# A change to a kernel

A Trainium2 kernel in raw Bass. Each change is traced through the code before it is run; then its result is given, and at the end why.

## The inputs

From the reference program:

~~~python
D_MODEL = 1024
BATCH = 1
SEQ = 512
DEPTH = 1
D_MIX = D_MODEL
ATTN_HEAD_DIM = 64
ATTN_HEADS = (D_MIX // 2) // ATTN_HEAD_DIM
ATTN_KV_HEADS = 2
ATTN_WIDTH = ATTN_HEADS * ATTN_HEAD_DIM
ATTN_KV_WIDTH = ATTN_KV_HEADS * ATTN_HEAD_DIM
WINDOW = 128
BLOCK = 128
ROPE_THETA = 10000.0
GLA_HEADS = 4
GLA_WIDTH = D_MIX - ATTN_WIDTH
GLA_DV = GLA_WIDTH // GLA_HEADS
GLA_DK = GLA_DV // 2
GLA_QK_WIDTH = GLA_HEADS * GLA_DK
GLA_GATE_RANK = 16
GLA_GATE_TAU = 16.0
GLA_CHUNK = 64
D_FF = 2816
PLE_DIM = 256
EPS = 1e-6
IN_SIZES = (ATTN_WIDTH, ATTN_KV_WIDTH, ATTN_KV_WIDTH,
            GLA_QK_WIDTH, GLA_QK_WIDTH, GLA_WIDTH, GLA_GATE_RANK, GLA_WIDTH)
D_IN = sum(IN_SIZES)
DEPTH_2 = 2
MEM_LEN = 256
BLOCK_Q = 128
CONV_W = 3
CONV_CH = D_MODEL // 2
DIFF_HEADS = 4
DIFF_HEAD_DIM = 64
DIFF_V_DIM = 2 * DIFF_HEAD_DIM
DIFF_QK = DIFF_HEADS * 2 * DIFF_HEAD_DIM
DIFF_WIDTH = DIFF_HEADS * DIFF_V_DIM
EVEN_IN = 3 * CONV_CH + 2 * DIFF_QK + DIFF_WIDTH
SB_HEADS = 16
def setup_inputs(seed=0):
    out = dict(first_inputs(seed))
    for name, value in second_inputs(seed + 1).items():
        if name != "x":
            out[name + "_2"] = value
    return out
def setup_inputs(seed=0):
    import zlib
    import numpy as np
    out = dict(_drawn_inputs(seed))
    spreads = {}
    factors = {'q_norm': 8.0,
     'k_norm': 7.386,
     'attn_sinks': 8.0,
     'ple_gate_norm': 4.704,
     'norm_xattn_2': 8.0,
     'norm_mem_2': 8.0,
     'norm_ffn_2': 3.997,
     'even_q_gain_2': 7.149,
     'even_k_gain_2': 7.4,
     'even_subln_2': 6.174,
     'x_q_gain_2': 8.0,
     'x_k_gain_2': 8.0}
    for name, (base, spread) in spreads.items():
        noise = np.random.default_rng([zlib.crc32(name.encode()), seed]).standard_normal(out[name].shape)
        drawn = base * np.exp(spread * noise) if base else spread * noise
        out[name] = __import__('jax').numpy.asarray(drawn.astype(out[name].dtype))
    for name, factor in factors.items():
        out[name] = (out[name] * factor).astype(out[name].dtype)
    return out
~~~

## The kernel

This version passes the check below. Parts that the changes do not touch are left out, as marked.

~~~python
from contextlib import ExitStack
import concourse.bass as bass
import numpy as np
from concourse import mybir
P = 128
SEQ = 512
D = 1024
KT = D // P
DFF = 2816
FT = DFF // P
EPS = 1e-6
NEG = -1e30
TILES = 16
SLAB = TILES * P
NB = SEQ // P
# ... lines 16 to 23 left out
MLP_SLABS = sum(GROUPS) + DOWN * len(GROUPS)
MIX1_SLABS = 10
EVEN_SLABS = 12
ODD_SLABS = 12
# ... lines 28 to 30 left out
AT_MLP2 = AT_MIX1 + MIX1_SLABS + DOWN
AT_PLE = AT_MLP2 + MLP_SLABS
AT_EVEN = AT_PLE + 1 + DOWN
AT_CROSS0 = AT_EVEN + EVEN_SLABS + DOWN
AT_CONV0 = AT_CROSS0 + CROSS_SLABS + DOWN
AT_ODD = AT_CONV0 + MLP_SLABS
# ... lines 37 to 42 stand in the diff
LAM0 = 0.8 - 0.6
SLIDE_ITEMS = [(t, b) for t in range(4) for b in range(NB)]
# ... lines 45 to 50 stand in the diff
LEVELS = 7
def column_map(sizes):
    at, out = 0, {}
    for name, n in sizes:
        out[name] = at
        at += n
# ... lines 57 to 63 left out
class Signals:
    def __init__(self, eng):
        self.eng, self.sems, self.n, self.per, self.i = eng, {}, {}, {}, 0
    def done(self, sem):
        k = sem.name
        self.n[k] = self.n.get(k, 0) + 1
        self.eng.wait_ge(sem, self.i * self.per.get(k, 0) + self.n[k])
    def enter(self, i, per):
        self.i, self.per, self.start = i, {s.name: n for s, n in per.items()}, dict(self.n)
    def leave(self, turns):
        for k, n in self.n.items():
            begun = self.start.get(k, 0)
            assert n - begun == self.per.get(k, 0), k
            self.n[k] = begun + turns * (n - begun)
        self.i, self.per = 0, {}
def build(nc, wstream, gains, conv_w, lam_in, base, rope, later, gla_masks, alibi, gate_up,
          x_in, p_in, mem_in, out):
    ctx = ExitStack()
    with ctx:
        def sb(name, shape, dt=FP32, scope=ctx):
            return scope.enter_context(nc.sbuf_tensor(name, shape, dt))
# ... lines 85 to 92 stand in the diff
        w_raw = sb("w_raw", [P, 2, SLAB])
        w_hi = sb("w_hi", [P, 4, SLAB], FP32R)
        w_lo = sb("w_lo", [P, 4, SLAB], FP32R)
        cbase = sb("cbase", [P, 3, P])
        ident, ones, halves = cbase[:, 0, :], cbase[:, 1, :], cbase[:, 2, :]
        g_sb = sb("g_sb", [P, GAINS])
        stat = sb("stat", [P, 32])
        sq = sb("sq", [P, 2, SEQ])
# ... lines 101 to 162 left out
            with ExitStack() as t:
                cr_m = sb("cr_m", [P, KT, MEM], FP32, t)
            cr_s = sb("cr_s", [P, 2, 2, MEM], FP32, s)
            cr_pt = sb("cr_pt", [P, 2, 4 * P], FP32, s)
        with ExitStack() as s:
            od_q = sb("od_q", [P, KT, SEQ], FP32, s)
# ... lines 169 to 174 stand in the diff
        w_ready = sem("w_ready")
        slab_done = sem("slab_done")
        acc_free = sem("acc_free")
        x_landed = sem("x_landed")
        base_landed = sem("base_landed")
        gains_landed = sem("gains_landed")
# ... lines 181 to 196 left out
        v_step = sem("v_step")
        a_step = sem("a_step")
# ... lines 199 to 222 left out
        p_cut = sem("p_cut")
        emb_done = sem("emb_done")
        gate_scaled = sem("gate_scaled")
        gated = sem("gated")
        lam_sums = sem("lam_sums")
        lam_exps = sem("lam_exps")
# ... lines 229 to 239 stand in the diff
        aux = {k: sem("landed_" + k) for k in
               ["m1_c", "gup", "gl_mask", "p", "bias", "lam", "mem0", "mem1", "taps0", "taps1", "od_mask"]}
        out_written = sem("out_written")
        SS = 4
        def acc(c, j):
            return ps[:, 2 * (c % 2) + j, :]
# ... lines 246 to 254 left out
        def _(sp):
# ... lines 256 to 261 left out
            pairs = (SLABS - 2) // 2
            with sp.Fori(0, pairs) as i:
# ... lines 264 to 268 left out
            for s in range(2 + 2 * pairs, SLABS):
                sp.wait_ge(w_ready, s - 1)
                sp.dma_start(w_raw[:, s % 2, :], wstream[s]).then_inc(w_landed[s % 2], 16)
            sp.wait_ge(acc_free, SLABS + 2)
            sp.dma_start(out, x[:].rearrange("p k n -> p (k n)")).then_inc(out_written, 16)
            sp.wait_ge(out_written, 16)
        @block.gpsimd
        def _(pool):
# ... lines 277 to 289 stand in the diff
            mm_ = nc.tensor.matmul
            def start_slab(c, off=0):
                pe.wait_ge(w_ready, off + (c + 1))
                pe.wait_ge(acc_free, off + (c + 1))
            def to_features(c, off=0, hi=op_hi, lo=op_lo, kt=KT, cols=SEQ, wait=None):
                start_slab(c, off)
                for k in range(kt):
                    if wait is not None:
                        pe.wait_ge(wait[0], wait[1] + (k + 1))
                    for j in range(2):
                        o, w = acc(c, j)[:, 0:cols], slice((j * kt + k) * P, (j * kt + k + 1) * P)
                        mm_(o, w_hi[:, c % 4, w], hi[:, k, 0:cols], start=(k == 0), stop=False)
                        mm_(o, w_hi[:, c % 4, w], lo[:, k, 0:cols], start=False, stop=False)
                        mm = mm_(o, w_lo[:, c % 4, w], hi[:, k, 0:cols], start=False, stop=(k == kt - 1))
                mm.then_inc(slab_done, 1)
            def to_positions(c, hi=op_hi, lo=op_lo, rows=SEQ):
# ... lines 306 to 308 left out
                for r in range(rows // P):
                    o = acc_rows(c)[:, r, :]
                    for k in range(KT):
                        xh, xl = hi[:, k, r * P:(r + 1) * P], lo[:, k, r * P:(r + 1) * P]
                        mm_(o, xh, wh[:, k, :], start=(k == 0), stop=False)
                        mm_(o, xl, wh[:, k, :], start=False, stop=False)
                        mm = mm_(o, xh, wl[:, k, :], start=False, stop=(k == KT - 1))
                mm.then_inc(slab_done, 1)
            def sum_squares(tiles, mat=ones, cols=SEQ, bank=SS):
                if n["job"] >= 1:
                    pe.wait_ge(rs_ready, n["job"])
                for k in range(tiles):
                    pe.wait_ge(sq_ready, n["sq"] + 1)
                    mm_(ps[:, bank, 0:cols], mat, sq[:, n["sq"] % 2, 0:cols],
                        start=(k == 0), stop=(k == tiles - 1)).then_inc(sq_summed, 1)
                    n["sq"] += 1
                n["job"] += 1
            def sum_rows(cols=SEQ, columns=True):
# ... lines 327 to 332 left out
                mm = mm_(ps[:, SS, 0:cols], ones, sums[:, 0:cols], start=True, stop=True)
                if columns:
                    for b in range(cols // P):
                        mm = mm_(ps[:, 5, b:b + 1], sums[:, b * P:(b + 1) * P], ones[:, 0:1],
# ... lines 337 to 339 left out
            def mlp(at):
# ... lines 341 to 347 left out
                with pe.Fori(0, 2) as i:
# ... lines 349 to 361 left out
            def scores(it, parts, read):
                if it - n["it"] >= 2:
                    pe.wait_ge(read, it - 1)
                for j, (pairs, width) in enumerate(parts):
                    for a, (l, r) in enumerate(pairs):
                        mm = mm_(ps[:, 4 + 2 * (it % 2) + j, 0:width], l, r,
                                 start=(a == 0), stop=(a == len(pairs) - 1))
                mm.then_inc(s_ready, 1)
            def flips(it, blocks, bank):
# ... lines 371 to 373 left out
                for b, src in enumerate(blocks):
                    mm = nc.tensor.transpose(ps[:, bank + it % 2, b * P:(b + 1) * P], src, ident)
# ... lines 376 to 391 left out
            def rotate(tile, job):
# ... lines 393 to 395 left out
                mm_(ps[:, 5, :], m1_c[:, 2 * SEQ:2 * SEQ + P], tile, start=True, stop=True).then_inc(rot_ready, 1)
# ... lines 397 to 405 left out
            pe.wait_ge(aux["m1_c"], 16)
# ... lines 407 to 416 left out
            pe.wait_ge(aux["gup"], 16)
# ... lines 418 to 427 left out
            def slide_scores(t, b):
                lo = max(b - 1, 0) * P
# ... lines 430 to 538 left out
            def diff_out(it, h, b):
                if b == 0 and h >= 2:
                    pe.wait_ge(tile_ready, TILES_DIFF + h - 1)
                for a in range(b + 1):
                    mm = mm_(ps[:, 2 + h % 2, b * P:(b + 1) * P], ev_v[:, a, h * P:(h + 1) * P],
# ... lines 544 to 549 left out
            def cross(at, layer):
# ... lines 551 to 553 left out
                def project_keys(h):
# ... lines 555 to 558 left out
                    for k in range(KT):
                        if h == 0:
                            pe.wait_ge(mem_ready, KT * layer + k + 1)
                        for j in range(2):
                            o, w = ps[:, keys, j * MEM:(j + 1) * MEM], slice((j * KT + k) * P, (j * KT + k + 1) * P)
                            mm_(o, w_hi[:, c % 4, w], cr_mhi[:, k, :], start=(k == 0 and j == 0), stop=False,
                                skip_group_check=True)
                            mm_(o, w_hi[:, c % 4, w], cr_mlo[:, k, :], start=False, stop=False,
                                skip_group_check=True)
                            mm = mm_(o, w_lo[:, c % 4, w], cr_mhi[:, k, :], start=False, stop=(k == KT - 1),
                                     skip_group_check=True)
                    mm.then_inc(slab_done, 1)
                def project_values(h):
# ... lines 572 to 575 left out
                    for r in range(2):
                        o = ps[:, values, r * 256:(r + 1) * 256]
                        for k in range(KT):
                            xh, xl = cr_mhi[:, k, r * P:(r + 1) * P], cr_mlo[:, k, r * P:(r + 1) * P]
                            mm_(o, xh, wh[:, k, :], start=(k == 0), stop=False)
                            mm_(o, xl, wh[:, k, :], start=False, stop=False)
                            mm = mm_(o, xh, wl[:, k, :], start=False, stop=(k == KT - 1))
# ... lines 583 to 595 left out
                sum_squares(2, ones, MEM, keys)
                i0, N = n["it"], len(CROSS_ITEMS)
                for i in range(N + 2):
                    if i < N:
# ... lines 600 to 604 left out
                        for j in range(2):
                            at_q = slice((2 * half + j) * P, (2 * half + j + 1) * P)
                            for k in range(2):
                                mm = mm_(ps[:, 4 + i % 2, j * MEM:(j + 1) * MEM], cr_q[:, 2 * h + k, at_q],
                                         cr_k[:, 2 * h + k, :], start=(k == 0), stop=(k == 1))
                        mm.then_inc(s_ready, 1)
                        if half:
                            if h < 3:
                                sum_squares(2, ones, MEM, keys)
# ... lines 614 to 626 left out
                    if i >= 2:
# ... lines 628 to 632 left out
                        for d in range(2):
                            for a in range(2):
                                mm = mm_(ps[:, out_bank(h, d), half * 256:half * 256 + 256],
# ... lines 636 to 642 left out
            mlp(AT_CONV0)
            for d in range(8):
                to_features(AT_ODD + d, wait=(op_ready, n["op"]) if d == 0 else None)
                if d == 0:
                    sum_rows()
            for d in range(8, 12):
# ... lines 649 to 674 stand in the diff
                if h % 2 == 0 and t >= 2:
# ... lines 676 to 692 stand in the diff
        @block.scalar
        def _(act):
            done = Signals(act).done
            n = {"sq": 0, "job": 0, "tile": 0, "it": 0, "h": 0, "conv": 0, "summed": 0, "xsq": 0, "norm": 0}
            f_ = nc.scalar.activation
            def high(c, off=0, half=0):
                if c >= SLABS:
# ... lines 700 to 705 left out
                f_(w_hi[:, c % 4, :], w_raw[:, c % 2, :], ACT.Copy).then_inc(w_hi_ready, 1)
            def logs_and_exps():
                nc.scalar.preload_act_table_set("natural_log_exp_and_others")
            def load(name, dst, src):
                act.dma_start(dst, src).then_inc(aux[name], 16)
            def square(src):
                if n["sq"] >= 2:
                    act.wait_ge(sq_summed, n["sq"] - 1)
                f_(sq[:, n["sq"] % 2, 0:src.shape[1]], src, ACT.Square).then_inc(sq_ready, 1)
                n["sq"] += 1
            def square_made(src, slab=None):
# ... lines 717 to 721 left out
                square(src)
            def inverse_rms(size, cols=SEQ, tiles=1, bank=SS):
# ... lines 724 to 727 left out
                f_(rs[:, 0:cols], ps[:, bank, 0:cols], ACT.Ln, bias=gcol("eps"), scale=1.0 / size).then_inc(a_step, 1)
                done(a_step)
                f_(rs[:, 0:cols], rs[:, 0:cols], ACT.Exp, scale=-0.5).then_inc(rs_ready, 1)
                n["job"] += 1
            def square_sum(src):
                if n["xsq"] >= 2:
                    act.wait_ge(xsq_used, n["xsq"] - 1)
                f_(sq[:, n["xsq"] % 2, 0:src.shape[1]], src, ACT.Square).then_inc(xsq_ready, 1)
                n["xsq"] += 1
            def norm_x(name, at, early, update=None):
                def high_part(k):
                    f_(op_hi[:, k, :], x[:, k, :], ACT.Copy, scale=gcol(name, k)).then_inc(op_hi_ready, 1)
# ... lines 740 to 760 left out
            def inverse_rms_x(row=rs_x, columns=rs_col[:, 0:NB]):
# ... lines 762 to 766 left out
                for dst, src in pairs:
                    f_(dst, src, ACT.Ln, bias=gcol("eps"), scale=1.0 / D).then_inc(a_step, 1)
                    done(a_step)
                for dst, _ in pairs:
                    ins = f_(dst, dst, ACT.Exp, scale=-0.5)
                ins.then_inc(rs_x_ready, 1)
            def mlp(at, conv=False):
# ... lines 774 to 776 left out
                def finish_up(c, f, i):
                    if conv:
                        act.wait_ge(scaled_ready, 8 * i + (n["h"] + f + 1))
                        act.wait_ge(h_ready, 8 * i + (n["h"] + f))
                        for j in range(2):
# ... lines 782 to 784 left out
                            f_(conv_buf[:, j, :], u_buf[:, j, :], ACT.Copy, scale=tap).then_inc(tap_ready, 1)
                        act.wait_ge(conv_ready, 8 * i + (n["conv"] + f + 1))
                        f_(sil[:, c % 2, :], conv_buf[:, 0, :], ACT.Silu).then_inc(sil_ready, 1)
                    else:
                        act.wait_ge(scaled_ready, 8 * i + (n["h"] + f + 1))
                        f_(sil[:, c % 2, :], sil[:, c % 2, :], ACT.Silu).then_inc(sil_ready, 1)
# ... lines 791 to 796 left out
                with act.Fori(0, 2) as i:
# ... lines 798 to 807 left out
            def exponentials(it, s, width, scale=None, sinks=None):
                act.wait_ge(m_ready, it + 1)
                st = 16 * (it % 2)
                for j in range(2):
                    o = s[:, it % 2, j, 0:width]
                    ins = f_(o, o if scale is None else ps[:, 4 + 2 * (it % 2) + j, 0:width], ACT.Exp,
                             bias=stat[:, st + 2 + j:st + 3 + j], scale=scale or 1.0,
# ... lines 815 to 819 left out
            def copy_turned(it, pt, width, bank=0):
# ... lines 821 to 823 left out
                f_(pt[:, it % 2, 0:width], ps[:, bank + it % 2, 0:width], ACT.Copy).then_inc(pt_copied, 1)
# ... lines 825 to 861 left out
            f_(sp, m1_la[:].rearrange("p a n -> p (a n)"), ACT.Abs).then_inc(a_step, 1)
            done(a_step)
            f_(sp, sp, ACT.Exp, scale=-1.0).then_inc(a_step, 1)
            done(a_step)
            f_(sp, sp, ACT.Ln, bias=1.0).then_inc(soft_ready, 1)
# ... lines 867 to 874 left out
            f_(m1_gog[:], m1_gog[:], ACT.Silu).then_inc(silu_ready, 1)
# ... lines 876 to 878 left out
            for l in range(LEVELS + 2):
                act.wait_ge(gl_e_ready, l + 1)
                f_(gl_e[:], gl_e[:], ACT.Exp).then_inc(gl_x_ready, 1)
            act.wait_ge(gl_e_ready, LEVELS + 3)
            f_(gl_end[:], gl_end[:], ACT.Exp).then_inc(gl_x_ready, 1)
            act.wait_ge(gl_kt_ready, 1)
            for t in range(2):
                f_(gl_kn[:, t, 0:NB - 1, :], ps[:, 4 + t, 0:(NB - 1) * P].rearrange("p (b n) -> p b n", n=P),
                   ACT.Copy).then_inc(gl_kn_ready, 1)
# ... lines 888 to 901 left out
            def gate(d):
                for j in range(2):
                    act.wait_ge(gate_scaled, 2 * d + j + 1)
                    f_(pl_g[:, j, :], pl_g[:, j, :], ACT.Sigmoid).then_inc(gated, 1)
# ... lines 906 to 926 left out
            f_(stat[:, 12:14], stat[:, 12:14], ACT.Exp).then_inc(lam_exps, 1)
# ... lines 928 to 935 left out
            def cross(at, layer):
# ... lines 937 to 940 left out
                act.wait_ge(aux[f"mem{layer}"], 16)
                for k in range(KT):
                    if layer == 0:
                        square_sum(cr_m[:, k, :])
                    f_(cr_mhi[:, k, :], cr_m[:, k, :], ACT.Copy, scale=gcol(f"mem{layer}", k)
# ... lines 946 to 961 left out
                for i in range(N + 1):
                    if i < N:
# ... lines 964 to 966 left out
                        for j in range(2):
                            ins = f_(cr_s[:, it % 2, j, :], ps[:, 4 + i % 2, j * MEM:(j + 1) * MEM], ACT.Exp,
                                     bias=stat[:, st + 2 + j:st + 3 + j], scale=(2 * P) ** -0.5,
# ... lines 970 to 986 left out
            act.wait_ge(aux["taps0"], 16)
            mlp(AT_CONV0, True)
            norm_x("mix1", AT_ODD, True)
            load("od_mask", od_mask[:].rearrange("p a b -> p (a b)"), later)
            for d in range(12):
                high(AT_ODD + d + 3)
# ... lines 993 to 1019 stand in the diff
            norm_x("f1", AT_CONV1, False)
            load("taps1", cw[:].rearrange("p f a b -> p (f a b)"), conv_w[1])
            act.wait_ge(aux["taps1"], 16)
            mlp(AT_CONV1, True)
        @block.vector
        def _(dve):
# ... lines 1026 to 1030 left out
            def cut(src, hi, lo, signal):
                v.tensor_copy(hi, src).then_inc(v_step, 1)
                done(v_step)
                v.tensor_tensor(lo, src, hi.bitcast(FP32), ALU.subtract).then_inc(signal, 1)
                done(signal)
            def operand(k, src):
                cut(src, op_hi[:, k, :], op_lo[:, k, :], op_ready)
                n["op"] += 1
            def apply(dst, src, gain, cols=SEQ, last=True):
                dve.wait_ge(rs_ready, n["job"] + 1)
                ins = v.scalar_tensor_tensor(dst, src, gain, rs[:, 0:cols], ALU.mult, ALU.mult)
# ... lines 1042 to 1048 left out
            def low_part(name, k):
# ... lines 1050 to 1052 left out
                v.scalar_tensor_tensor(op_lo[:, k, :], x[:, k, :], gcol(name, k), op_hi[:, k, :].bitcast(FP32),
                                       ALU.mult, ALU.subtract).then_inc(op_ready, 1)
                done(op_ready)
            def add_squares(k, cols=SEQ):
                src = sq[:, n["xsq"] % 2, 0:cols]
                n["xsq"] += 1
                dve.wait_ge(xsq_ready, n["xsq"])
                if k == 0:
                    v.tensor_copy(sums[:, 0:cols], src).then_inc(xsq_used, 1)
                else:
                    v.tensor_tensor(sums[:, 0:cols], sums[:, 0:cols], src, ALU.add).then_inc(xsq_used, 1)
# ... lines 1064 to 1082 left out
            def onto_x(c, d, off=0, half=1.0):
                dve.wait_ge(slab_done, off + (c + 1))
                for j in range(2):
                    ins = v.scalar_tensor_tensor(x[:, 2 * d + j, :], acc(c, j), half, x[:, 2 * d + j, :],
                                                 ALU.mult, ALU.add)
# ... lines 1088 to 1093 left out
            def keep(c, dsts, scale=None):
                dve.wait_ge(slab_done, c + 1)
                for j, dst in enumerate(dsts):
                    rows = dst.shape[0]
                    if scale is None:
                        ins = v.tensor_tensor(dst, acc(c, j)[0:rows, :], rs_x[0:rows, :], ALU.mult)
                    else:
                        ins = v.scalar_tensor_tensor(dst, acc(c, j), scale, rs_x[:], ALU.mult, ALU.mult)
# ... lines 1102 to 1111 left out
            def update_and_norm(c, name, scale=1.0, early=False):
                for d in range(DOWN - 1):
                    onto_x(c + d, d, 0, scale)
                last = lambda: onto_x(c + DOWN - 1, DOWN - 1, 0, scale)
# ... lines 1116 to 1119 left out
            def mlp(at, name, conv=False, scale=0.5):
                def up(c, f, i):
                    dve.wait_ge(slab_done, 12 * i + (c + 1))
                    if conv:
# ... lines 1124 to 1127 left out
                        for j in range(2):
                            dve.wait_ge(tap_ready, 16 * i + (n["taps"] + 2 * f + j + 1))
                            buf, u = conv_buf[:, j, :], u_buf[:, j, :]
                            w1, w0 = (cw[:, bass.ds(8 * i + f, 1), j, t:t + 1].rearrange("p a b -> p (a b)")
                                      for t in (1, 0))
                            v.scalar_tensor_tensor(buf[:, 1:SEQ], u[:, 0:SEQ - 1], w1, buf[:, 1:SEQ],
                                                   ALU.mult, ALU.add).then_inc(v_step, 1)
                            done(v_step)
                            v.scalar_tensor_tensor(buf[:, 2:SEQ], u[:, 0:SEQ - 2], w0, buf[:, 2:SEQ],
                                                   ALU.mult, ALU.add).then_inc(v_step if j else conv_ready, 1)
# ... lines 1138 to 1151 left out
                    v.tensor_tensor(h_lo[:, slot, :], tmp[:], h_hi[:, slot, :].bitcast(FP32),
                                    ALU.subtract).then_inc(h_ready, 1)
# ... lines 1154 to 1171 left out
            def maxima(it, s, width, scale, bias=None, sinks=None):
# ... lines 1173 to 1175 left out
                if bias is not None:
                    if it - n["it"] >= 2:
                        dve.wait_ge(pt_ready, it - 1)
                    src = s[:, it % 2, :, 0:width]
                    for j in range(2):
                        v.scalar_tensor_tensor(src[:, j, :], raw[:, j, :], scale, bias,
                                               ALU.mult, ALU.add).then_inc(v_step, 1)
                        done(v_step)
                    scale = 1.0
                else:
                    if it - n["it"] >= 2:
                        dve.wait_ge(pt_ready, it - 1)
                    src = raw
                mx, negm = stat[:, st:st + 2], stat[:, st + 2:st + 4]
                v.tensor_reduce(mx, src, AX, ALU.max).then_inc(v_step, 1)
# ... lines 1191 to 1194 left out
                v.tensor_scalar(negm, mx, -scale, None, ALU.mult).then_inc(m_ready, 1)
                done(m_ready)
            def probabilities(it, s, width, sinks=False, lam=None):
# ... lines 1198 to 1200 left out
                if sinks:
                    v.tensor_tensor(total, total, stat[:, st + 6:st + 8], ALU.add).then_inc(v_step, 1)
# ... lines 1203 to 1211 left out
                else:
# ... lines 1213 to 1216 left out
                    v.scalar_tensor_tensor(a, b, r[:, 1:2], a, ALU.mult, ALU.add).then_inc(p_ready, 1)
# ... lines 1218 to 1238 left out
            def rotated(tile):
# ... lines 1240 to 1246 left out
                v.tensor_tensor(tile, tile, tmp[:], ALU.add).then_inc(v_step, 1)
# ... lines 1248 to 1253 left out
            dve.wait_ge(aux["m1_c"], 16)
# ... lines 1255 to 1270 left out
            for t in range(2):
                v.tensor_scalar(m1_la[:, t, :], ps[:, 6 + t, :], gcol("gate_b", t), None,
                                ALU.add).then_inc(z_ready, 1)
# ... lines 1274 to 1278 left out
            v.scalar_tensor_tensor(la, la, 0.0, sq[:].rearrange("p a n -> p (a n)"),
                                   ALU.min, ALU.subtract).then_inc(v_step, 1)
# ... lines 1281 to 1283 left out
            for t in range(2):
                for b in range(NB):
                    at = slice(b * P, (b + 1) * P)
                    v.tensor_tensor_scan(m1_b[:, t, at], ones, m1_la[:, t, at], 0.0, ALU.mult, ALU.add).then_inc(v_step, 1)
# ... lines 1288 to 1306 left out
            def gl_decays(l):
# ... lines 1308 to 1311 left out
                v.tensor_tensor(ee[:, :, 0:half], mid, bb[:, :, 0:half], ALU.subtract).then_inc(v_step, 1)
                done(v_step)
                v.tensor_tensor(ee[:, :, half:size], bb[:, :, half:size], mid, ALU.subtract).then_inc(gl_e_ready, 1)
# ... lines 1315 to 1330 left out
            dve.wait_ge(aux["gl_mask"], 16)
# ... lines 1332 to 1342 left out
            v.tensor_tensor(gl_e[:].rearrange("p (a n) -> p a n", n=P), ends.to_broadcast([P, 2 * NB, P]),
                            blocks, ALU.subtract).then_inc(gl_e_ready, 1)
# ... lines 1345 to 1382 left out
            dve.wait_ge(aux["p"], 16)
# ... lines 1384 to 1419 left out
            for d in range(4):
# ... lines 1421 to 1431 left out
                for back in (1, 2):
                    v.scalar_tensor_tensor(y[:, back:SEQ], u[:, 0:SEQ - back], tap[2 - back],
                                           y[:, back:SEQ], ALU.mult, ALU.add).then_inc(v_step, 1)
# ... lines 1435 to 1458 left out
            dve.wait_ge(aux["lam"], 16)
            dve.wait_ge(aux["bias"], 16)
# ... lines 1461 to 1464 left out
            v.tensor_reduce(stat[:, 12:14], ev_c[:, 0, 0:P].rearrange("p (a n) -> p a n", a=2), AX,
                            ALU.add).then_inc(lam_sums, 1)
# ... lines 1467 to 1469 left out
            v.tensor_tensor(neg_lam, stat[:, 13:14], stat[:, 12:13], ALU.subtract).then_inc(v_step, 1)
            done(v_step)
            v.tensor_scalar(neg_lam, neg_lam, -LAM0, None, ALU.add).then_inc(v_step, 1)
# ... lines 1473 to 1494 left out
            def cross(at, layer):
                use_rs_x()
                for k in range(KT):
# ... lines 1498 to 1500 left out
                    v.scalar_tensor_tensor(cr_mlo[:, k, :], cr_m[:, k, :], gcol(f"mem{layer}", k),
                                           cr_mhi[:, k, :].bitcast(FP32), ALU.mult, ALU.subtract
# ... lines 1503 to 1564 left out
            dve.wait_ge(aux["taps0"], 16)
            mlp(AT_CONV0, "mix1", True, 1.0)
            use_rs_x()
            for d in range(4):
                keep(AT_ODD + d, [od_q[:, 2 * d, :], od_q[:, 2 * d + 1, :]], scale=0.125)
            for d in range(4):
                keep(AT_ODD + 4 + d, [od_k[:, 2 * d, :], od_k[:, 2 * d + 1, :]])
            for d in range(4):
# ... lines 1573 to 1614 stand in the diff
            update_and_norm(AT_ODD + ODD_SLABS, "x1")
            cross(AT_CROSS1, 1)
            dve.wait_ge(aux["taps1"], 16)
            mlp(AT_CONV1, None, True, 1.0)
def _tiles(w, columns):
    kt = w.shape[0] // P
    out = []
    for c in columns:
        t = np.zeros((w.shape[0], P), w.dtype)
# ... lines 1624 to 1626 left out
def _pair(a, b):
    s = np.zeros((P, SLAB), a.dtype)
    flat = np.concatenate([a.reshape(P, -1), b.reshape(P, -1)], axis=1)
    s[:, :flat.shape[1]] = flat
    return s
def _features(w):
    t = _tiles(w, [w[:, i:i + P] for i in range(0, w.shape[1], P)])
    if len(t) % 2:
        t.append(np.zeros_like(t[0]))
    return [_pair(t[i], t[i + 1]) for i in range(0, len(t), 2)]
def _positions(w):
    pad = -w.shape[1] % 256
    if pad:
        w = np.concatenate([w, np.zeros((w.shape[0], pad), w.dtype)], axis=1)
# ... lines 1641 to 1652 left out
def _by_partition(v):
    return np.asarray(v).reshape(-1, P).T
def _shape_constants():
    f = np.float32
    i, j = np.arange(P)[:, None], np.arange(P)[None, :]
    base = np.concatenate([i == j, np.ones((P, P)), (i // 64) == (j // 64)], axis=1).astype(f)
    inv = (f(10000.0) ** (-np.arange(0, 64, 2, dtype=f) / f(64))).astype(f)
    ang = (np.arange(SEQ, dtype=f)[None, :] * np.tile(inv, 4)[:, None]).astype(f)
    turn = np.zeros((P, P), f)
    for m in range(P):
        turn[m + 32 if m % 64 < 32 else m - 32, m] = -1.0 if m % 64 < 32 else 1.0
    q, k = np.arange(P)[:, None], np.arange(2 * P)[None, :]
# ... lines 1665 to 1671 stand in the diff
        gla.append((i // size == j // size) & (i % size < half) & (j % size >= half))
    gla = np.concatenate(gla, axis=1).astype(f)
    dist = np.arange(P)[:, None] + (NB - 1) * P - np.arange(SEQ)[None, :]
    slopes = 2.0 ** (-8.0 * np.arange(1, 5) / 4)
    alibi = np.concatenate([np.where(dist >= 0, -s * dist, NEG) for s in slopes], axis=1).astype(f)
    return base, rope, later, gla, alibi
def lay_out(i):
    w_in = i["w_in"][0]
    aq, ak, av, gq, gk, gv, glr, gog = np.split(w_in, np.cumsum([512, 128, 128, 256, 256, 512, 16])[:7], axis=1)
# ... lines 1681 to 1683 left out
    w_out = np.concatenate([w_out[:512].reshape(8, 64, D)[order].reshape(512, D), w_out[512:]])
    kg = _tiles(w_in, [ak, glr])
    slabs = _mlp(i["ffn1_w_gate"][0], i["ffn1_w_up"][0], i["ffn1_w_down"][0])
    slabs += _features(aq) + [_pair(kg[0], kg[1])] + _positions(np.concatenate([av, gv[:, :P]], axis=1))
# ... lines 1688 to 1691 left out
    slabs += [np.concatenate([t.reshape(P, 2 * P) for t in pt], axis=1)]
    slabs += _features(i["ple_w_gate"][0])
    ew = i["even_w_in_2"][0]
    for t in range(4):
        slabs += _features(np.concatenate([ew[:, 512 + t * P:512 + (t + 1) * P],
                                           ew[:, 1024 + t * P:1024 + (t + 1) * P]], axis=1))
# ... lines 1698 to 1710 left out
    assert len(slabs) == SLABS, len(slabs)
    bp = _by_partition
    twice = lambda v: np.concatenate([v, v])
    cols = {
# ... lines 1715 to 1719 left out
        "sinks": np.broadcast_to(i["attn_sinks"][0][order], (P, 8)),
        "econv": np.transpose(i["even_conv_2"][0].reshape(3, 4, P), (2, 1, 0)).reshape(P, 12),
        "eps": np.full((P, 1), EPS, np.float32),
# ... lines 1723 to 1730 left out
    gains = np.concatenate([cols[name] for name, _ in GAIN_SIZES], axis=1)
    taps = np.stack([w.reshape(3, 2, FT, P).transpose(3, 2, 1, 0).reshape(P, -1) for w in i["ffn_conv_2"]])
    base, rope, later, gla, alibi = _shape_constants()
    turned = lambda a: np.ascontiguousarray(a.reshape(a.shape[0], -1, P).transpose(2, 1, 0)).reshape(P, -1)
    return {
        "wstream": np.stack(slabs), "gains": gains, "conv_w": taps,
        "lam": np.broadcast_to(i["even_lambda_2"][0].reshape(1, 256), (P, 256)),
        "base": base, "rope": rope, "later": later, "gla_masks": gla, "alibi": alibi,
# ... lines 1739 to 1741 left out
def kernel(**inputs):
# ... lines 1743 to 1746 left out
    for name, a in lay_out({k: np.asarray(v) for k, v in inputs.items()}).items():
        arrays[f"in_{name}_dram"] = np.ascontiguousarray(a)
        args[name] = nc.dram_tensor(f"in_{name}_dram", a.shape, FP32, kind="ExternalInput").ap()
    out = nc.dram_tensor("out_0_dram", (P, KT * SEQ), FP32, kind="ExternalOutput").ap()
    build(nc, args["wstream"], args["gains"], args["conv_w"], args["lam"], args["base"], args["rope"],
          args["later"], args["gla_masks"], args["alibi"], args["gate_up"], args["x"], args["p"],
# ... lines 1753 to 1755 left out
    return np.ascontiguousarray(got.transpose(2, 1, 0)).reshape(1, SEQ, D)
~~~

## The check

Each version is built for the chip and then run in the instruction-level simulator with its race detector on. The run must end, and the outputs must be finite and agree with the reference within bounds. A version can fail by a data race, a semaphore race, a deadlock, NaN or inf, wrong values, a read of memory that it has not written, or a refusal by the build. The simulator fills memory that was never written with NaN and refuses most reads of bytes that still belong to an earlier tile. The race detector takes semaphore waits and drains, with what follows from them, as order. Queue order serves between TensorE's matmuls and transposes, except in the row-tile case below; on another engine it does not order a compute instruction's write after an earlier compute instruction's read, whatever the distance. It also counts as data races, when nothing orders them, two engines on one PSUM bank and 32-partition quadrant, reads included; two matmuls from different row tiles of one tiling mode into one bank and quadrant; and two Pool instructions in which different Q7 cores both read or both write the same 16 partitions, the cores being counted from each operand's start partition. A wait on an engine's compute instruction covers its earlier compute instructions. Most reads of SBUF or PSUM bytes last written under another tensor's name are refused, padding included.

## Change 1, to the kernel above

~~~diff
--- before.py
+++ after.py
@@ -37,6 +37,8 @@
 AT_CROSS1 = AT_ODD + ODD_SLABS + DOWN
 AT_CONV1 = AT_CROSS1 + CROSS_SLABS + DOWN
 SLABS = AT_CONV1 + MLP_SLABS
+BEFORE_STICK = AT_ODD + ODD_SLABS + 3
+assert BEFORE_STICK % 4 == 0
 TRI = 10 * P
 OFF = [0, 4 * P, 7 * P, 9 * P]
 M1C = 2 * SEQ + P + 2 * P
@@ -45,6 +47,9 @@
 DIFF_ITEMS = [(h, b) for h in range(4) for b in range(NB)]
 CROSS_ITEMS = [(h, half) for h in range(4) for half in range(2)]
 STICK_ITEMS = 16 * NB
+STICK_DEPTH = 4
+SOFTPLUS_LINEAR = 30.0
+Z_BANKS = [4, 5, 6, 7, 0, 1]
 OP_SLIDE = 2 * KT
 TILES_PLE = 4
 TILES_DIFF = TILES_PLE + KT - 1
@@ -85,8 +90,9 @@
         def sem(name):
             return ctx.enter_context(nc.semaphore(name))
         with ExitStack() as s:
-            od_lb = sb("od_lb", [P, 2, TRI], FP32, s)
-            od_l1 = sb("od_l1", [P, 2, TRI], FP32, s)
+            od_a = sb("od_a", [P, 2, TRI], FP32, s)
+            od_hi = sb("od_hi", [P, 2, TRI], FP32R, s)
+            od_lo = sb("od_lo", [P, 2, TRI], FP32R, s)
         op_hi = sb("op_hi", [P, KT, SEQ], FP32R)
         op_lo = sb("op_lo", [P, KT, SEQ], FP32R)
         x = sb("x", [P, KT, SEQ])
@@ -169,6 +175,8 @@
             od_k = sb("od_k", [P, KT, SEQ], FP32, s)
             od_v = sb("od_v", [P, NB, D], FP32, s)
             od_mask = sb("od_mask", [P, 3, P], FP32, s)
+            od_later = sb("od_later", [P, 2, P], FP32R, s)
+            od_s = sb("od_s", [P, STICK_DEPTH, SEQ], FP32, s)
         ps = ctx.enter_context(nc.psum_tensor("ps", [P, 8, SEQ], FP32))
         w_landed = [sem(f"w_landed{i}") for i in range(2)]
         w_hi_ready = sem("w_hi_ready")
@@ -229,11 +237,14 @@
         mem_hi_ready = sem("mem_hi_ready")
         mem_ready = sem("mem_ready")
         z_done = sem("z_done")
-        z_read = sem("z_read")
+        capped_ready = sem("capped_ready")
         sp_ready = sem("sp_ready")
-        l1_ready = sem("l1_ready")
-        tail_ready = sem("tail_ready")
+        softplus_ready = sem("softplus_ready")
+        softplus_hi = sem("softplus_hi")
+        softplus_cut = sem("softplus_cut")
+        later_ready = sem("later_ready")
         arg_ready = sem("arg_ready")
+        a_made = sem("a_made")
         a_ready = sem("a_ready")
         stick_ready = sem("stick_ready")
         o_read = sem("o_read")
@@ -277,13 +288,28 @@
             def low(c):
                 nc.gpsimd.tensor_tensor(w_lo[:, c % 4, :], w_raw[:, c % 2, :],
                                         w_hi[:, c % 4, :].bitcast(FP32), ALU.subtract).then_inc(w_ready, 1)
-            with pool.Fori(0, SLABS // 4) as i:
-                for c in range(4):
-                    pool.wait_ge(w_hi_ready, 4 * i + (c + 1))
+            def lows(first, end):
+                turns = (end - first) // 4
+                with pool.Fori(0, turns) as i:
+                    for c in range(4):
+                        pool.wait_ge(w_hi_ready, 4 * i + (first + c + 1))
+                        low(c)
+                for c in range(first + 4 * turns, end):
+                    pool.wait_ge(w_hi_ready, c + 1)
                     low(c)
-            for s in range(SLABS // 4 * 4, SLABS):
-                pool.wait_ge(w_hi_ready, s + 1)
-                low(s)
+            lows(0, BEFORE_STICK)
+            for i in range(STICK_ITEMS):
+                h, kb = i // NB, NB - 1 - i % NB
+                w = SEQ - kb * P
+                src = od_s[:, i % STICK_DEPTH, 0:w]
+                hi, lo = (t[:, h % 2, OFF[kb]:OFF[kb] + w] for t in (od_hi, od_lo))
+                pool.wait_ge(softplus_ready, i + 1)
+                if h >= 2:
+                    pool.wait_ge(arg_ready, NB * (h - 1))
+                nc.gpsimd.tensor_copy(hi, src).then_inc(softplus_hi, 1)
+                pool.wait_ge(softplus_hi, i + 1)
+                nc.gpsimd.tensor_tensor(lo, src, hi.bitcast(FP32), ALU.subtract).then_inc(softplus_cut, 1)
+            lows(BEFORE_STICK, SLABS)
         @block.tensor
         def _(pe):
             n = {"op": 0, "h": 0, "sq": 0, "job": 0, "rot": 0, "it": 0, "xsq": 0, "norm": 0}
@@ -649,26 +675,25 @@
                 to_positions(AT_ODD + d)
             n["op"] += KT
             pe.wait_ge(acc_free, AT_ODD + ODD_SLABS + 2)
-            pe.wait_ge(aux["od_mask"], 16)
             def stick_scores(i):
                 h, kb = i // NB, NB - 1 - i % NB
                 j = 64 * (h % 2)
-                if i >= 2:
-                    pe.wait_ge(z_read, i - 1)
-                mm_(ps[:, 4 + i % 2, 0:SEQ - kb * P], od_k[j:j + 64, h // 2, kb * P:(kb + 1) * P],
-                    od_q[j:j + 64, h // 2, kb * P:SEQ], start=True, stop=True).then_inc(z_done, 1)
-            def stick_tail(i):
+                if i >= len(Z_BANKS):
+                    pe.wait_ge(a_made, i - len(Z_BANKS) + 1)
+                mm_(ps[:, Z_BANKS[i % len(Z_BANKS)], 0:SEQ - kb * P],
+                    od_k[j:j + 64, h // 2, kb * P:(kb + 1) * P], od_q[j:j + 64, h // 2, kb * P:SEQ],
+                    start=True, stop=True, skip_group_check=True).then_inc(z_done, 1)
+            def stick_exponent(i):
                 h, kb = i // NB, NB - 1 - i % NB
                 w = SEQ - kb * P
-                pe.wait_ge(l1_ready, i + 1)
-                if i >= 2:
-                    pe.wait_ge(arg_ready, i - 1)
+                pe.wait_ge(softplus_cut, i + 1)
                 for b in range(kb, NB):
                     a0 = (b - kb) * P
-                    mm = mm_(ps[:, 6 + i % 2, a0:w], od_mask[:, 0, :] if b == kb else ones,
-                             od_l1[:, h % 2, OFF[b]:OFF[b] + w - a0], start=(b == kb), stop=(b == NB - 1),
-                             skip_group_check=True)
-                mm.then_inc(tail_ready, 1)
+                    for part in (od_hi, od_lo):
+                        mm = mm_(ps[:, Z_BANKS[i % len(Z_BANKS)], a0:w], od_later[:, 0 if b == kb else 1, :],
+                                 part[:, h % 2, OFF[b]:OFF[b] + w - a0], start=False, stop=True,
+                                 skip_group_check=True)
+                mm.then_inc(arg_ready, 1)
             def stick_out(h):
                 t, j = h // 2, 64 * (h % 2)
                 pe.wait_ge(a_ready, NB * (h + 1))
@@ -676,17 +701,18 @@
                     pe.wait_ge(o_read, t - 1)
                 for kb in range(NB):
                     mm = mm_(ps[j:j + 64, 2 + t % 2, kb * P:SEQ], od_v[:, kb, h * 64:(h + 1) * 64],
-                             od_lb[:, h % 2, OFF[kb]:OFF[kb] + SEQ - kb * P], start=(kb == 0),
+                             od_a[:, h % 2, OFF[kb]:OFF[kb] + SEQ - kb * P], start=(kb == 0),
                              stop=(kb == NB - 1), skip_group_check=True)
                 mm.then_inc(stick_ready, 1)
+            pe.wait_ge(later_ready, 1)
             N = STICK_ITEMS
-            for i in range(N + 3):
+            for i in range(N + 5):
                 if i < N:
                     stick_scores(i)
-                if 1 <= i <= N:
-                    stick_tail(i - 1)
-                if i >= 3 and (i - 3) % NB == NB - 1:
-                    stick_out((i - 3) // NB)
+                if 3 <= i < N + 3:
+                    stick_exponent(i - 3)
+                if i >= 5 and (i - 5) % NB == NB - 1:
+                    stick_out((i - 5) // NB)
             project(AT_ODD + ODD_SLABS)
             cross(AT_CROSS1, 1)
             mlp(AT_CONV1)
@@ -993,27 +1019,28 @@
                 if d == 0:
                     inverse_rms_x()
             N = STICK_ITEMS
-            def softplus(i):
+            act.wait_ge(aux["od_mask"], 16)
+            f_(od_later[:], od_mask[:, 0:2, :], ACT.Copy).then_inc(later_ready, 1)
+            def soft(i):
                 w = (i % NB + 1) * P
-                buf = sq[:, i % 2, 0:w]
-                act.wait_ge(z_done, i + 1)
-                if i >= 2:
-                    act.wait_ge(l1_ready, i - 1)
-                f_(buf, ps[:, 4 + i % 2, 0:w], ACT.Abs).then_inc(a_step, 1)
-                done(a_step)
-                f_(buf, buf, ACT.Exp, scale=-1.0).then_inc(a_step, 1)
+                buf = od_s[:, i % STICK_DEPTH, 0:w]
+                act.wait_ge(capped_ready, i + 1)
+                f_(buf, buf, ACT.Exp).then_inc(a_step, 1)
                 done(a_step)
                 f_(buf, buf, ACT.Ln, bias=1.0).then_inc(sp_ready, 1)
             def weights(i):
                 h, kb = i // NB, NB - 1 - i % NB
-                a = od_lb[:, h % 2, OFF[kb]:OFF[kb] + SEQ - kb * P]
+                w = SEQ - kb * P
                 act.wait_ge(arg_ready, i + 1)
-                f_(a, a, ACT.Exp).then_inc(a_ready, 1)
-            for i in range(N + 2):
+                if h >= 2:
+                    act.wait_ge(stick_ready, h - 1)
+                f_(od_a[:, h % 2, OFF[kb]:OFF[kb] + w], ps[:, Z_BANKS[i % len(Z_BANKS)], 0:w],
+                   ACT.Exp).then_inc(a_made, 1)
+            for i in range(N + 3):
                 if i < N:
-                    softplus(i)
-                if i >= 2:
-                    weights(i - 2)
+                    soft(i)
+                if i >= 3:
+                    weights(i - 3)
             for d in range(DOWN):
                 high(AT_ODD + ODD_SLABS + d + 3)
             cross(AT_CROSS1, 1)
@@ -1573,42 +1600,43 @@
                 keep_rows(AT_ODD + 8 + d, od_v[:, :, d * 256:(d + 1) * 256])
             dve.wait_ge(aux["od_mask"], 16)
             N = STICK_ITEMS
-            def logs(i):
+            def capped(i):
+                w = (i % NB + 1) * P
+                z = ps[:, Z_BANKS[i % len(Z_BANKS)], 0:w]
+                dve.wait_ge(z_done, i + 1)
+                if i >= STICK_DEPTH:
+                    dve.wait_ge(softplus_cut, i - STICK_DEPTH + 1)
+                v.tensor_scalar(od_s[:, i % STICK_DEPTH, 0:w], z, SOFTPLUS_LINEAR, None, ALU.min
+                                ).then_inc(capped_ready, 1)
+                done(capped_ready)
+            def softplus(i):
+                w = (i % NB + 1) * P
+                buf = od_s[:, i % STICK_DEPTH, 0:w]
+                dve.wait_ge(sp_ready, i + 1)
+                v.tensor_tensor(buf, ps[:, Z_BANKS[i % len(Z_BANKS)], 0:w], buf, ALU.max).then_inc(v_step, 1)
+                done(v_step)
+                v.tensor_tensor(buf[:, 0:P], buf[:, 0:P], od_mask[:, 2, :], ALU.mult).then_inc(softplus_ready, 1)
+                done(softplus_ready)
+            def masked_weights(i):
                 h, kb = i // NB, NB - 1 - i % NB
-                w = SEQ - kb * P
-                z = ps[:, 4 + i % 2, 0:w]
-                lb, l1 = (t[:, h % 2, OFF[kb]:OFF[kb] + w] for t in (od_lb, od_l1))
-                if h >= 2 and i % NB == 0:
-                    dve.wait_ge(stick_ready, h - 1)
-                dve.wait_ge(sp_ready, i + 1)
-                v.scalar_tensor_tensor(lb, z, 0.0, sq[:, i % 2, 0:w], ALU.min, ALU.subtract).then_inc(v_step, 1)
-                done(v_step)
-                v.tensor_tensor(l1, lb, z, ALU.subtract).then_inc(z_read, 1)
-                done(z_read)
-                v.tensor_tensor(lb[:, 0:P], lb[:, 0:P], od_mask[:, 2, :], ALU.add).then_inc(v_step, 1)
-                done(v_step)
-                dve.wait_ge(z_read, i + 1)
-                v.tensor_tensor(l1[:, 0:P], l1[:, 0:P], od_mask[:, 1, :], ALU.mult).then_inc(l1_ready, 1)
-                done(l1_ready)
-            def exponent(i):
-                h, kb = i // NB, NB - 1 - i % NB
-                w = SEQ - kb * P
-                lb = od_lb[:, h % 2, OFF[kb]:OFF[kb] + w]
-                dve.wait_ge(tail_ready, i + 1)
-                v.tensor_tensor(lb, lb, ps[:, 6 + i % 2, 0:w], ALU.add).then_inc(arg_ready, 1)
-                done(arg_ready)
+                a = od_a[:, h % 2, OFF[kb]:OFF[kb] + P]
+                dve.wait_ge(a_made, i + 1)
+                v.scalar_tensor_tensor(a, a, 3e38, od_mask[:, 2, :], ALU.min, ALU.mult).then_inc(a_ready, 1)
+                done(a_ready)
             def stick_out(h):
                 if h % 2:
                     dve.wait_ge(stick_ready, h + 1)
                     v.tensor_copy(od_q[:, h // 2, :], ps[:, 2 + (h // 2) % 2, :]).then_inc(o_read, 1)
                     done(o_read)
-            for i in range(N + 5):
+            for i in range(N + 6):
                 if i < N:
-                    logs(i)
+                    capped(i)
                 if 1 <= i <= N:
-                    exponent(i - 1)
-                if i >= 5 and (i - 5) % NB == NB - 1:
-                    stick_out((i - 5) // NB)
+                    softplus(i - 1)
+                if 4 <= i < N + 4:
+                    masked_weights(i - 4)
+                if i >= 6 and (i - 6) % NB == NB - 1:
+                    stick_out((i - 6) // NB)
             dve.wait_ge(o_read, KT)
             for t in range(KT):
                 operand(t, od_q[:, t, :])
@@ -1665,7 +1693,7 @@
     rel = k - P - q
     band = np.where((rel <= 0) & (rel > -P), 0.0, NEG)
     rope = np.concatenate([np.cos(ang), np.sin(ang), turn, band], axis=1).astype(f)
-    later = np.concatenate([i > j, j > i, np.where(j > i, 0.0, NEG)], axis=1).astype(f)
+    later = np.concatenate([-1.0 * (i >= j), -np.ones((P, P)), j > i], axis=1).astype(f)
     gla = [i == j]
     for l in range(1, LEVELS + 1):
         size, half = 1 << l, 1 << (l - 1)
~~~

### Trace

1. The hunks in order.
   - Constants: `BEFORE_STICK` with an assert on 4; `STICK_DEPTH` 4, cap 30.0, `Z_BANKS` of six banks.
   - SBUF, early scope: `od_lb`, `od_l1` become `od_a`, `od_hi`, `od_lo`, the last two FP32R. Odd scope: `od_later` and `od_s` are added.
   - Semaphores: `z_read`, `l1_ready`, `tail_ready` go; `capped_ready`, `softplus_ready`, `softplus_hi`, `softplus_cut`, `later_ready`, `a_made` come.
   - Pool: the slab loop is split by `lows`, with 64 hi/lo cuts between.
   - PE: scores go to `Z_BANKS`; `stick_exponent` accumulates into the same bank; lags are 3 and 5.
   - ACT: `od_later`, `soft`, and `weights` reading PSUM. DVE: `capped`, `softplus`, `masked_weights`.
   - Host: `later` has new signs and a 0/1 third block.

2. Does the assert hold? DOWN and GROUPS stand in left-out lines. KT of 8 feature tiles in pairs gives DOWN = 4; a turn of `12 * i` slabs over FT = 22 gives groups 8, 8, 6, so 34 MLP slabs. Cross has four slabs each for q, k and v, 12. With AT_MIX1 = 34: AT_MLP2 48, AT_PLE 82, AT_EVEN 87, AT_CROSS0 103, AT_CONV0 119, AT_ODD 153, `BEFORE_STICK` 168 = 4·42. The inferred figures satisfy it.

3. Pool slabs. ACT issues `high(AT_ODD + d + 3)` for d up to 11, so slab 167 is the last before the stick section and `w_hi_ready` can reach 168. `lows(0, 168)` ends on exactly that wait. The second call has first = 168; `low(c)` with c = 0..3 picks slots 168 % 4 = 0 onward, and the tail uses c itself. PE needs slab 164 before the stick part, so it does not depend on Pool's later slabs. Slab 168 is cut only after the 64 items, while `project` starts at 165. No cycle here.

4. SBUF overlay. The early scope closes before `op_hi`, so it appears to share those bytes. New size: 3·2·1280·4 = 30720 bytes, against 32768 for `op_hi` plus `op_lo`; it stays within. The odd scope grows by 1024 + 8192 bytes; its peak against the other scopes cannot be formed from the printed lines.
   Could a write to `od_hi` hit a late read of `op_hi`? Pool writes after `softplus_ready`, which follows `z_done`, which follows PE's `acc_free` wait for all odd slabs. Afterwards DVE's `operand` follows `o_read` at 8, hence every `stick_ready`, hence all exponent matmuls. Both ends are ordered.

5. Written before read, under the right name? `od_a` is filled over width w by ACT before DVE touches its first P columns. For kb, `stick_exponent` reads OFF[b] for b ≥ kb; kb runs 3, 2, 1, 0, so those pieces were cut earlier in the head or just now under `softplus_cut` i + 1. `od_later` is written by ACT after `aux["od_mask"]` reaches 16, and PE waits `later_ready`. All bytes have a writer.

6. `od_s` reuse, depth 4. Item 4's `capped` waits `softplus_cut` ≥ 1, Pool's last reading instruction of item 0, which covers its copy. Within an item the chain is capped → ACT Exp, Ln → DVE max, mask → Pool. Each in-place step has a `done` or a semaphore. `od_hi` for head 2 (i = 8) waits `arg_ready` ≥ 4, all matmuls of head 0. `od_a` for head 2 waits `stick_ready` ≥ 1. Pool's second instruction waits `softplus_hi`, which it alone raises once per item.

7. PSUM banks. Item i uses bank `Z_BANKS[i % 6]`; item 6 returns to bank 4 and waits `a_made` ≥ 1, ACT's read of item 0. DVE's two reads came earlier: they lead to `softplus_cut`, then the exponent matmul, then ACT. So PE, DVE and ACT never overlap in one bank.
   Banks 0 and 1 were projection accumulators; `acc_free` at AT_ODD + 14 covers their readers, as the final SP wait of SLABS + 2 covers all slabs. `stick_out` keeps banks 2 and 3. `project` afterwards follows `op_ready`, hence ACT's last PSUM read.

8. Row tiles. Scores contract 64 rows at partition 0 or 64. Adjacent items use different banks; reuse six items later follows ACT's read. The 128-row exponent follows its own scores through `softplus_cut`, so the row-tile exception finds no unordered pair.

9. Does start=False add to z? The Trainium skill says a matmul without `first_mm` adds where the bit is set, that reads by other engines leave bits alone, and that a synchronised read in mid-group is allowed. The score matmul set bits over columns 0:w in all four quadrants. No other start=True reaches that bank before item i + 6. The first exponent block spans 0:w and later ones start at `a0`, inside it.

10. Arithmetic. With lhsT `-(i >= j)`, output row m gets −Σ over p ≥ m of softplus; later blocks get −1 everywhere. So the bank holds z − softplus(z) − later sums: log sigmoid plus the old tail. The mask `j > i` is query after key, which matches the old NEG mask.
    Softplus is max(z, ln(1 + exp(min(z, 30)))); at 30 the difference from z is far below fp32 resolution, and exp(30) is about 1e13, finite. Hi/lo keeps precision in FP32R, and −1 and 0 are exact.
    Masked diagonal entries keep a bare z, so Exp could overflow for z above 88. `ALU.min` with 3e38 precedes the multiply by 0, so inf·0 does not arise. Unmasked arguments are at most about zero.

11. Deadlock trace, middle trip i = 20. PE scores(20) needs `a_made` 15: ACT weights(14) at its trip 17. exponent(17) needs the cut of item 17, whose DVE softplus is in trip 18 and needs only z up to 18. DVE capped(20) needs the cut of item 16, made from trip 17. masked_weights(16) needs ACT trip 19, whose soft(19) needs capped(19), and PE exponent(16) in trip 19. ACT weights(20) opens head 5 and needs `stick_ready` 4, head 3's `stick_out` in PE trip 20, which needs `a_ready` 16, DVE masking of item 15 in trip 19. All are earlier.
    Last trips: PE runs to 68, doing exponent(63) at 66 and head 15's output at 68; DVE runs to 69, so its output copy of head 15 comes at 69. ACT's weights(63) is at 66. `o_read` reaches 8.

12. Legality and counts. Pool touches only SBUF. Each DVE tensor_tensor has one PSUM input. ACT may read PSUM. FP32R operands are paired with FP32R and written as such. `done` on `capped_ready`, `softplus_ready` and `a_ready` matches one DVE increment per item. On ACT one `a_step` per item goes with one `done`. Three more semaphores net stay small against the 256 on the core, of which some are reserved.

13. Weighing. No fault was found. The riskiest access is the in-bank accumulation over a z that DVE also reads, closed by `pe.wait_ge(softplus_cut, i + 1)` before and `pe.wait_ge(a_made, i - len(Z_BANKS) + 1)` after. Residual doubt lies in the SBUF peak and the hidden slab constants. The forecast is a pass.

Verdict before the run: it passes the check (chance of passing: 85 in 100).

### Result

The version passed the check.

## Why change 1 passed

A near version was refused by the build:

~~~text
AssertionError: scalar_tensor_tensor: in0 and in1 cannot both be in PSUM; an instruction reads at most one non-scalar input from PSUM (copy one to SBUF first)
  line 1779, in kernel: build(nc, args["wstream"], args["gains"], args["conv_w"], args["lam"], args["base"], args["rope"],
  line 1050, in build: @block.vector
  line 1633, in _: minus_abs(i)
  line 1608, in minus_abs: v.scalar_tensor_tensor(od_s[:, i % STICK_DEPTH, 0:w], z, -1.0, z, ALU.mult, ALU.min
~~~

From that version to this one:

~~~diff
--- before.py
+++ after.py
@@ -49,4 +49,5 @@
 STICK_ITEMS = 16 * NB
 STICK_DEPTH = 4
+SOFTPLUS_LINEAR = 30.0
 Z_BANKS = [4, 5, 6, 7, 0, 1]
 OP_SLIDE = 2 * KT
@@ -237,5 +238,5 @@
         mem_ready = sem("mem_ready")
         z_done = sem("z_done")
-        nz_ready = sem("nz_ready")
+        capped_ready = sem("capped_ready")
         sp_ready = sem("sp_ready")
         softplus_ready = sem("softplus_ready")
@@ -1024,5 +1025,5 @@
                 w = (i % NB + 1) * P
                 buf = od_s[:, i % STICK_DEPTH, 0:w]
-                act.wait_ge(nz_ready, i + 1)
+                act.wait_ge(capped_ready, i + 1)
                 f_(buf, buf, ACT.Exp).then_inc(a_step, 1)
                 done(a_step)
@@ -1600,5 +1601,5 @@
             dve.wait_ge(aux["od_mask"], 16)
             N = STICK_ITEMS
-            def minus_abs(i):
+            def capped(i):
                 w = (i % NB + 1) * P
                 z = ps[:, Z_BANKS[i % len(Z_BANKS)], 0:w]
@@ -1606,13 +1607,12 @@
                 if i >= STICK_DEPTH:
                     dve.wait_ge(softplus_cut, i - STICK_DEPTH + 1)
-                v.scalar_tensor_tensor(od_s[:, i % STICK_DEPTH, 0:w], z, -1.0, z, ALU.mult, ALU.min
-                                       ).then_inc(nz_ready, 1)
-                done(nz_ready)
+                v.tensor_scalar(od_s[:, i % STICK_DEPTH, 0:w], z, SOFTPLUS_LINEAR, None, ALU.min
+                                ).then_inc(capped_ready, 1)
+                done(capped_ready)
             def softplus(i):
                 w = (i % NB + 1) * P
                 buf = od_s[:, i % STICK_DEPTH, 0:w]
                 dve.wait_ge(sp_ready, i + 1)
-                v.scalar_tensor_tensor(buf, ps[:, Z_BANKS[i % len(Z_BANKS)], 0:w], 0.0, buf, ALU.max, ALU.add
-                                       ).then_inc(v_step, 1)
+                v.tensor_tensor(buf, ps[:, Z_BANKS[i % len(Z_BANKS)], 0:w], buf, ALU.max).then_inc(v_step, 1)
                 done(v_step)
                 v.tensor_tensor(buf[:, 0:P], buf[:, 0:P], od_mask[:, 2, :], ALU.mult).then_inc(softplus_ready, 1)
@@ -1631,5 +1631,5 @@
             for i in range(N + 6):
                 if i < N:
-                    minus_abs(i)
+                    capped(i)
                 if 1 <= i <= N:
                     softplus(i - 1)
~~~

The place where this change could most easily break is the softplus, whose usual form reads the score z twice while z now stays in PSUM. `v.tensor_scalar(od_s[...], z, SOFTPLUS_LINEAR, None, ALU.min)` reads z once beside an immediate, and `v.tensor_tensor(buf, ps[...], buf, ALU.max)` pairs one PSUM operand with the SBUF buffer.

The near version formed min(-z, z) by passing z as both tensor inputs of `scalar_tensor_tensor` in `minus_abs`. The build message names that line and states the rule: in0 and in1 cannot both be in PSUM. The PSUM page of the Trainium skill agrees that a VectorE instruction takes at most one tensor input from PSUM, and says that a second one is read as zeros with no error. On a chip that would give min(-z, 0), wrong for negative z; not run.

Taking max(z, ln(1 + exp(min(z, 30)))) leaves no instruction that reads z twice. The cap keeps Exp finite, and above 30 the max restores z.

The accumulation onto z is kept in order by `pe.wait_ge(softplus_cut, i + 1)` before it and `act.wait_ge(arg_ready, i + 1)` after it, with `a_made` guarding reuse of the bank.

The trace in hindsight. The forecast was right. Step 12 holds the deciding rule, though briefly, and steps 7, 9 and 11 close the ordering risks.

Step 12 is false in "Each DVE tensor_tensor has one PSUM input". The max has one; the following multiply of `buf[:, 0:P]` by `od_mask[:, 2, :]` has none. The rule is at most one, and it holds for both.

Step 2 rested on left-out constants, and step 4 on a scope overlay that is not fully printed and an SBUF peak that could not be formed. The pass settles that the assert holds and that the space suffices.

To carry over. When a change leaves a matmul result in PSUM and lets VectorE work on it there, count the tensor inputs of each VectorE instruction that lie in PSUM, counting one tensor passed twice as two.
